# A change to a kernel

A Trainium2 kernel in Tile. Each change is traced through the code before it is run; then its result is given, and at the end why.

## The inputs

From the reference program:

~~~python
D_MODEL = 1024
BATCH = 1
SEQ = 2048
DEPTH = 1
CTX_LEN = 256
GRID_W = 64
MIX_WIDTH = 2 * D_MODEL
CONV_WIDTH = MIX_WIDTH // 2
SSM_WIDTH = MIX_WIDTH - CONV_WIDTH
CONV_TAPS = 31
CONV_PAD = CONV_TAPS // 2
SSM_GROUP = 16
SSM_GROUPS = SSM_WIDTH // SSM_GROUP
SSM_STATE = 64
DT_MIN = 1e-3
DT_MAX = 1e-1
EPS = 1e-6
IN_COLS = 3 * CONV_WIDTH + 2 * SSM_WIDTH
SPLITS = (CONV_WIDTH, 2 * CONV_WIDTH, 3 * CONV_WIDTH, 3 * CONV_WIDTH + SSM_WIDTH)
U_START = 3 * CONV_WIDTH
kernel_name = 'hybrid_conformer_s5_prefix_dit_layer'
_first_inputs = setup_inputs
_narrow_inputs = setup_inputs
~~~

The reference program's inputs, by name, type and shape:

~~~text
x: float32 [1, 2048, 1024]
c: float32 [1, 1024]
ctx: float32 [1, 256, 1024]
c_ctx: float32 [1024]
norm_g: float32 [1, 1024]
w_ada: float32 [1, 1024, 3072]
b_ada: float32 [1, 3072]
w_in: float32 [1, 1024, 5120]
conv_dw: float32 [1, 31, 1024]
conv_db: float32 [1, 1024]
conv_ln_g: float32 [1, 1024]
conv_ln_b: float32 [1, 1024]
ssm_a_re: float32 [1, 2, 64, 64]
ssm_a_im: float32 [1, 2, 64, 64]
ssm_log_dt: float32 [1, 2, 64]
ssm_b_re: float32 [1, 2, 64, 64, 16]
ssm_b_im: float32 [1, 2, 64, 64, 16]
ssm_c_re: float32 [1, 2, 64, 16, 64]
ssm_c_im: float32 [1, 2, 64, 16, 64]
ssm_d: float32 [1, 1024]
ssm_glu_w: float32 [1, 1024, 1024]
ssm_glu_b: float32 [1, 1024]
w_out: float32 [1, 2048, 1024]
final_g: float32 [1024]
~~~

## The kernel

This version passes the check below. Parts that the changes do not touch are left out, as marked.

~~~python
import math
from contextlib import ExitStack
import concourse.bass as bass
import concourse.tile as tile
from concourse import mybir
F32 = mybir.dt.float32
F32R = mybir.dt.float32r
I32 = mybir.dt.int32
AF = mybir.ActivationFunctionType
ALU = mybir.AluOpType
MUL, ADD, SUB = ALU.mult, ALU.add, ALU.subtract
P = 128
D = 1024
SEQ = 2048
CTX = 256
T = 8
NC_ = SEQ // T
NX = CTX // T
NCOL = NC_ + NX
KT = D // P
NB = SEQ // 512
GR = 64
GH = 16
TAPS = 31
PAD = TAPS // 2
GRIDW = 64
ROWS = SEQ // GRIDW
EPS = 1e-6
LN_QUARTER = ((), (0, 5, 8, 10), (0, 4, 7, 9), (0, 4, 7, 9))
H_LAST = (0, 2, 1, 3)
EARLY = 5
U_BEHIND = (1, 2, 4, 5, 6)
RATE = 4.8
GATES_AHEAD = 2
X_AT = (0, 3, 7, 9)
SQ_H = (0, 1)
MAGIC = 12582912.0
TWO_PI = 2.0 * math.pi
S_C, S_NG, S_BA, S_DW, S_DB, S_LG, S_LB, S_GB, S_D = 0, 16, 24, 48, 296, 304, 312, 320, 328
S_W = 344
C_ID, C_INV, C_POS, C_MASK, C_HPI, C_32, C_MAG = 0, 128, 256, 544, 560, 561, 562
C_W = 564
def _rsqrt(nc, pool, v, n, tag):
    it = pool.tile([P, n], I32, tag=f"{tag}i", name=f"{tag}i")
    y = pool.tile([P, n], I32, tag=f"{tag}y", name=f"{tag}y")
    p = pool.tile([P, n], F32, tag=f"{tag}p", name=f"{tag}p")
    nc.vector.tensor_scalar(it, v.bitcast(I32), 1, None, op0=ALU.logical_shift_right)
    nc.vector.tensor_scalar(y, it, -1.0, 1597463007.0, op0=MUL, op1=ADD)
    yf = y.bitcast(F32)
    for _ in range(3):
        nc.vector.scalar_tensor_tensor(p, yf, -0.5, yf, op0=MUL, op1=MUL)
        nc.vector.tensor_tensor(p, p, v, op=MUL)
        nc.vector.scalar_tensor_tensor(yf, p, 1.5, yf, op0=ADD, op1=MUL)
    return yf
class K:
    pass
def build(ctx: ExitStack, tc: tile.TileContext, ins: dict, out: bass.AP):
    nc = tc.nc
    DR = bass.MemoryType.DRAM
    PS = bass.MemoryType.PSUM
    const = ctx.enter_context(tc.tile_pool(name="const", bufs=1))
    dram = ctx.enter_context(tc.tile_pool(name="dram", bufs=1, space=DR))
    wp = ctx.enter_context(tc.tile_pool(name="wp", bufs=2))
    stage = ctx.enter_context(tc.tile_pool(name="stage", bufs=3))
    mm = ctx.enter_context(tc.tile_pool(name="mm", bufs=3, space=PS))
    parstack = ExitStack()
    par = parstack.enter_context(tc.tile_pool(name="par", bufs=1))
    u_d = [dram.tile([P, SEQ], F32, name=f"u_d{i}") for i in range(KT)]
    uc_d = [dram.tile([P, CTX], F32, name=f"uc_d{i}") for i in range(KT)]
    y_d = [dram.tile([P, SEQ], F32, name=f"y_d{i}") for i in range(KT)]
    sg_d = [dram.tile([P, SEQ], F32, name=f"sg_d{i}") for i in range(KT)]
    cg_d = [dram.tile([P, SEQ], F32, name=f"cg_d{i}") for i in range(KT)]
    cv_d = [dram.tile([P, SEQ], F32, name=f"cv_d{i}") for i in range(KT)]
    toe_d = [dram.tile([P, 240], F32, name=f"toe_d{i}") for i in range(GR // 4)]
    f_d = [dram.tile([P, 2, 4, P], F32, name=f"f_d{i}") for i in range(GR // 4)]
    gate_d = dram.tile([2, D], F32, name="gate_d")
    mix_d = [dram.tile([4, P, 16, P], F32, name=f"mix_d{i}") for i in range(NB)]
    cst = const.tile([P, C_W], F32, name="cst")
    nc.sync.dma_start(cst, ins["consts"])
    sml = const.tile([P, S_W], F32, name="sml")
# ... lines 81 to 86 left out
    lre = par.tile([P, GR, T], F32, name="lre")
    lim = par.tile([P, GR, T], F32, name="lim")
    mag8, frq, frh, frl, kbr, kbi = (par.tile([P, GR], F32, name=n)
                                     for n in ("mag8", "frq", "frh", "frl", "kbr", "kbi"))
    ada = const.tile([P, 16, 2], F32, name="ada")
    ga = const.tile([P, KT, 2], F32, name="ga")
# ... lines 93 to 97 left out
    def mm3(ps, wh, wl, rh, rl, first, end, link=False):
        i = nc.tensor.matmul(ps, wh, rh, start=first, stop=False)
        if (first or link) and last[0] is not None:
            tc.add_manual_dep(i.ins, last[0].ins.name, mybir.DependencyInfo(
                mybir.DependencyClass.NoSync, mybir.DependencyReason.DATA), reason="order")
        nc.tensor.matmul(ps, wh, rl, start=False, stop=False)
        last[0] = nc.tensor.matmul(ps, wl, rh, start=False, stop=end)
    hh, xraw = {}, {}
    vstack, tstack, xstack, hstack, pstack = (ExitStack() for _ in range(5))
    vp = vstack.enter_context(tc.tile_pool(name="vp", bufs=2))
    tp = tstack.enter_context(tc.tile_pool(name="toe", bufs=1))
    xbp = xstack.enter_context(tc.tile_pool(name="xb", bufs=2))
    hpool = {}
    for nb in (0, 1, 3):
        hpool[nb] = hstack.enter_context(tc.tile_pool(name=f"h{nb}", bufs=1, side="right"))
    tstack2 = ExitStack()
    gpp = tstack2.enter_context(tc.tile_pool(name="gpp", bufs=1, space=PS))
    nps = pstack.enter_context(tc.tile_pool(name="nps", bufs=2, space=PS))
    order = [None]
    def inorder(i):
        if order[0] is not None:
            tc.add_manual_dep(i.ins, order[0].ins.name, mybir.DependencyInfo(
                mybir.DependencyClass.NoSync, mybir.DependencyReason.DATA), reason="order")
        order[0] = i
    def load_x(nb):
        for k in range(KT):
            if nb == 2:
                xt = hpool[3].tile([P, 512], F32, tag=f"s{k}", name="xt")
            elif k < 7:
                xt = hpool[nb].tile([P, 512], F32, tag=f"s{8 + k}", name="xt")
            else:
                xt = xbp.tile([P, 512], F32, tag="x", bufs=6, name="xt")
            inorder(nc.sync.dma_start(xt, ins["x_t"][k * P:(k + 1) * P, nb * 512:(nb + 1) * 512]))
            xraw[k, nb] = xt
    def diag(rs, nt):
        dg = stage.tile([P, nt, P], F32, tag="sa", name="dg")
        st(dg, ident.unsqueeze(1).to_broadcast([P, nt, P]), float(D), rs.unsqueeze(2).to_broadcast([P, nt, P]),
           op0=MUL, op1=MUL)
        return dg
    def squares(xts, n, nb=None):
        if nb not in (2, 3):
            ss = nps.tile([P, n], F32, tag="ss", bufs=1, name="ss")
        for k in range(KT):
            if nb in SQ_H:
                sq = hpool[nb].tile([P, n], F32, tag=f"s{k}", name="sq")
            elif nb is not None and k == 0:
                sq = stage.tile([P, n], F32, tag="sa", name="sqa")
            else:
                sq = xbp.tile([P, n], F32, tag="sq", name="sq")
            act(sq, xts[k], AF.Square)
            if nb not in (2, 3):
                q = k % 4
                nc.tensor.matmul(ss[32 * q:32 * q + 32], inv[:, 0:32], sq, start=(k < 4), stop=(k >= 4),
                                 skip_group_check=True)
            elif k == 0:
                sc, one = sq, inv[:, 0:1]
            else:
                pt(sc, sc, sq, op=ADD)
        if nb not in (2, 3):
            sc, one = stage.tile([P, n], F32, tag="sa", name="ssc"), cst[:, C_32:C_32 + 1]
            act(sc, ss, AF.Copy)
        return sc, one
    def rms(tag, sums, n):
        nt = n // P
        sc, one = sums
        tm = nps.tile([P, nt], F32, tag="misc", bufs=1, name="sst")
        for i in range(nt):
            nc.tensor.matmul(tm[:, i:i + 1], sc[:, i * P:(i + 1) * P], one, start=True, stop=True)
        v = const.tile([P, nt], F32, tag="nv" + tag, name="nv")
        vs(v, tm, EPS, None, op0=ADD)
        rs = _rsqrt(nc, const, v, nt, "nr" + tag)
        rb = nps.tile([P, n], F32, tag="rb", name="rb")
        dg = diag(rs, nt)
        for i in range(nt):
            nc.tensor.matmul(rb[:, i * P:(i + 1) * P], inv, dg[:, i], start=True, stop=True)
        return rb
    def modulate(xts, rb, n, which, part_of):
        for k in range(KT):
            hi, lo = part_of(k)
            sh_ = ada[:, k, which:which + 1]
            st(xts[k], xts[k], ga[:, k, which:which + 1], rb, op0=MUL, op1=MUL)
            act(hi, xts[k], AF.Identity, bias=sh_)
            st(lo, xts[k], sh_, hi.bitcast(F32), op0=ADD, op1=SUB)
    def xs_of(nb):
        return [xraw[k, nb] for k in range(KT)]
    def part_of(nb):
        def f(k):
            hh[k, nb] = (hpool[nb].tile([P, 512], F32R, tag=f"s{2 * k}", name="hi"),
                         hpool[nb].tile([P, 512], F32R, tag=f"s{2 * k + 1}", name="lo"))
            return hh[k, nb]
        return f
    def weights(src, pool=wp, tag=""):
        raw = wp.tile([P, KT, P], F32, tag="wraw", bufs=1, name="wraw")
        nc.sync.dma_start(raw, src)
        return split(raw, pool, tag)
    def split(raw, pool=wp, tag=""):
        hi = pool.tile([P, KT, P], F32R, tag=f"whi{tag}", name="whi")
        lo = pool.tile([P, KT, P], F32R, tag=f"wlo{tag}", name="wlo")
        act(hi, raw, AF.Copy)
        pt(lo, raw, hi.bitcast(F32), op=SUB)
        return hi, lo
    def project(w, rhs, nb, ks=range(KT), ps=None):
        if ps is None:
            ps = mm.tile([P, 512], F32, tag="mm", name="ps")
        for k in ks:
            rh, rl = rhs[k, nb]
            mm3(ps, w[0][:, k], w[1][:, k], rh, rl, k == 0, k == KT - 1, k == ks[0])
        return ps
    def chain(m):
        tc.add_manual_dep(m.ins, last[0].ins.name, mybir.DependencyInfo(
            mybir.DependencyClass.NoSync, mybir.DependencyReason.DATA), reason="order")
    def w_in(ct):
        return weights(ins["w_in"][ct])
    late = K()
    def both(first, held, then):
        yield from first
        while held:
            yield glu(*held.pop())
        yield from then
    dlast = [None]
    def dv(i):
        if dlast[0] is not None:
            tc.add_manual_dep(i.ins, dlast[0].ins.name, mybir.DependencyInfo(
                mybir.DependencyClass.NoSync, mybir.DependencyReason.DATA), reason="order")
        dlast[0] = i
    def conv_tile(ct):
        v = vp.tile([P, SEQ], F32, tag="v", name="v")
        if ct < KT // 2:
            vq = v.rearrange("p (e c a) -> p a e c", e=2, a=T // 2)
            half = [v.rearrange("p (e r m) -> p e r m", e=2, m=GRIDW // 2)[:, e] for e in range(2)]
        else:
            vq = v.rearrange("p (c a e) -> p a e c", e=2, a=T // 2)
            half = [v.rearrange("p (m e w) -> p e m w", e=2, w=GRIDW)[:, e] for e in range(2)]
        return v, vq, half
    def glu_gate(vq, ps, nb):
        act(vq[:, nb], ps.rearrange("p (j c) -> p j c", j=2), AF.Sigmoid)
    def glu(vq, ps, nb):
        return vt(vq[:, nb], ps.rearrange("p (j c) -> p j c", j=2), vq[:, nb], op=MUL)
    def taps(ct, v, half):
        row = ct < KT // 2
        kw = sml[:, S_DW + TAPS * ct:S_DW + TAPS * (ct + 1)]
        M = GRIDW // 2 if row else ROWS // 2
        shp = [P, ROWS, M] if row else [P, M, GRIDW]
        q_shp = [P, ROWS, M + 1] if row else [P, M + 1, GRIDW]
        def at(t_, lo, hi):
            return t_[:, :, lo:hi] if row else t_[:, lo:hi, :]
        S_ = late.fir.tile(shp, F32, tag="S", name="fS")
        p_ = late.fps.tile(shp, F32, tag="P", name="fP")
        q_ = late.fir.tile(q_shp, F32, tag="Q", name="fQ")
        r_ = late.fps.tile(shp, F32, tag="R", name="fR")
        tap = (lambda j: kw[:, 2 * j + 15:2 * j + 16], lambda j: kw[:, 2 * j + 14:2 * j + 15],
               lambda j: comb[:, ct, j + 7:j + 8])
        act(p_, half[0], AF.Identity, scale=tap[0](0), bias=db[:, 0, ct:ct + 1])
        act(at(q_, 1, M + 1), half[1], AF.Copy, scale=tap[1](0))
        nc.gpsimd.memset(at(q_, 0, 1), 0.0)
        yield vt(S_, half[0], half[1], op=ADD)
        late.fr = act(r_, S_, AF.Identity, scale=tap[2](0), bias=db[:, 1, ct:ct + 1])
        todo = [(n, acc, src, o, j) for n, (acc, src, js, o) in enumerate((
            (p_, half[0], range(-7, 8), 0), (q_, half[1], range(-7, 9), 1), (r_, S_, range(-7, 9), 0)))
            for j in sorted(js, key=abs)[1:]]
        rank = {}
        for x in todo:
            rank.setdefault(x[0], []).append(x)
        for i in range(15):
            for n in range(3):
                if i < len(rank[n]):
                    n, acc, src, o, j = rank[n][i]
                    lo_, hi_ = max(-o, -j), min(M, M - j)
                    yield st(at(acc, lo_ + o, hi_ + o), at(src, lo_ + j, hi_ + j), tap[n](j),
                             at(acc, lo_ + o, hi_ + o), op0=MUL, op1=ADD)
        if row:
            y = [v.rearrange("p (a e r b) -> p e r b a", a=T // 2, e=2, r=ROWS)[:, e] for e in range(2)]
            tk = [t_.rearrange("p r (b a) -> p r b a", a=T // 2) for t_ in (p_, r_, S_)]
            qk = [q_[:, :, i:i + M].rearrange("p r (b a) -> p r b a", a=T // 2) for i in range(2)]
        else:
            y = [v.rearrange("p (j m e b) -> p e m b j", j=T, m=M, e=2)[:, e] for e in range(2)]
            tk = [t_.rearrange("p m (b j) -> p m b j", j=T) for t_ in (p_, r_, S_)]
            qk = [q_[:, i:i + M, :].rearrange("p m (b j) -> p m b j", j=T) for i in range(2)]
        yield vt(y[0], tk[0], qk[0], op=ADD)
        yield vt(S_, p_, at(q_, 1, M + 1), op=ADD)
        yield vt(y[1], tk[1], tk[2], op=SUB)
        nc.sync.dma_start(cv_d[ct], v)
    def b_load(q):
        bq = late.fir.tile([P, 2, 16, GH], F32, tag="bq", name="bq")
        for i, nm in enumerate(("b_re", "b_im")):
            nc.sync.dma_start(bq[:, i], ins[nm][:, 16 * q:16 * q + 16, :])
        return bq
    def bbar(q, bq):
        g_ = slice(16 * q, 16 * q + 16)
        shp = [P, 16, GH]
        bb = late.fir.tile([P, 33, GH], F32, tag="bb", name="bb")
        tb = stage.tile(shp, F32, tag="sa", name="tb")
        bbr, bbn = bb[:, 0:16], bb[:, 16:32]
        nc.gpsimd.memset(bb[:, 32], 0.0)
        a, b = (t_[:, g_].unsqueeze(2).to_broadcast(shp) for t_ in (br, bi))
        dv(vt(bbr, bq[:, 0], a, op=MUL))
        dv(vt(tb, bq[:, 1], b, op=MUL))
        dv(vt(bbr, bbr, tb, op=SUB))
        dv(vt(bbn, bq[:, 0], b, op=MUL))
        dv(vt(tb, bq[:, 1], a, op=MUL))
        dv(st(bbn, bbn, -1.0, tb, op0=MUL, op1=SUB))
        return bb
    def toeplitz():
        for b4 in range(GR // 4):
            g0 = 4 * b4
            cc = late.fir.tile([P, 2, 4, GH], F32, tag="cc", bufs=2, name="cc")
            for i, nm in enumerate(("c_re", "c_im")):
                nc.sync.dma_start(cc[:, i], ins[nm][:, g0:g0 + 4, :])
            if b4 % 4 == 0:
                bq = b_load(b4 // 4)
            fs, sums = [], []
            for h in range(2):
                ff = tp.tile([P, 2, 2, T, GH], F32, tag="ff", bufs=2, name="ff")
                shp = [P, 2, T, GH]
                g_ = slice(g0 + 2 * h, g0 + 2 * h + 2)
                cr, ci = (cc[:, i, 2 * h:2 * h + 2].unsqueeze(2).to_broadcast(shp) for i in range(2))
                lr_, li_ = (l[:, g_].unsqueeze(3).to_broadcast(shp) for l in (lre, lim))
                for i, (p, q, op) in enumerate(((lr_, li_, SUB), (li_, lr_, ADD))):
                    pp = late.fir.tile(shp, F32, tag="pp", bufs=4, name="pp")
                    pt(ff[:, i], cr, p, op=MUL)
                    pt(pp, ci, q, op=MUL)
                    sums.append((ff[:, i], pp, op))
                fs.append(ff)
            yield
            if b4 % 4 == 0:
                bb = bbar(b4 // 4, bq)
            yield
            for f_, pp, op in sums:
                dv(vt(f_, f_, pp, op=op))
            for h in range(2):
                nc.sync.dma_start(f_d[b4][:, :, 2 * h:2 * h + 2], fs[h].rearrange("p i g j h -> p i g (j h)"))
            yield
            tz = gpp.tile([P, 512], F32, tag="g", name="tz")[:, 0:2 * P].rearrange("p (d q) -> p d q", d=2)
            first = True
            for d in range(2):
                for i in range(2):
                    for pr, par in ((0, 0), (0, 1), (1, 0), (1, 1)):
                        sl = slice(64 * par, 64 * par + 64)
                        q4, n = 2 * pr + par, 16 * i + 4 * (b4 % 4) + 2 * pr + d
                        m = nc.tensor.matmul(tz[32 * q4:32 * q4 + 32, d],
                                             bb[sl, n:n + 2, :].rearrange("p g h -> p (g h)"),
                                             fs[pr][sl, i, d].rearrange("p j h -> p (j h)"),
                                             start=(i == 0), stop=(i == 1), skip_group_check=True)
                        if first:
                            chain(m)
                        first = False
            last[0] = m
            yield
            tzs = late.fir.tile([P, 240], F32, tag="tzs", name="tzs")
            act(tzs[:, 0:128], tz[:, 1], AF.Copy)
            act(tzs[:, 128:240], tz[:, 0, 16:128], AF.Copy)
            dv(vt(tzs[:, 112:128], tzs[:, 112:128], tz[:, 0, 0:16], op=ADD))
            dv(st(tzs[:, 112:128], mask, sml[:, S_D + b4:S_D + b4 + 1], tzs[:, 112:128], op0=MUL, op1=ADD))
            nc.sync.dma_start(toe_d[b4], tzs)
    def scan_in(ct, w, nbs):
        for nb in nbs:
            ps = project(w, hh, nb)
            us = stage.tile([P, 512], F32, tag="sa", name="us")
            act(us.rearrange("p (j c) -> p j c", j=2)[:, ::-1], ps.rearrange("p (j c) -> p j c", j=2), AF.Copy)
            nc.sync.dma_start(u_d[ct][:, (NB - 1 - nb) * 512:(NB - nb) * 512], us)
    def scan_in_ctx(ct, w):
        ps = mm.tile([P, CTX], F32, tag="mm", name="psc")
        for k in range(KT):
            mm3(ps, w[0][:, k], w[1][:, k], late.hch[:, k], late.hcl[:, k], k == 0, k == KT - 1)
        us = late.sp.tile([P, CTX], F32, tag="usc", bufs=4, name="usc")
        act(us.rearrange("p (j c) -> p j c", j=T)[:, ::-1], ps.rearrange("p (j c) -> p j c", j=T), AF.Copy)
        nc.sync.dma_start(uc_d[ct], us)
    gates = [(16 + ct, cg_d[ct]) for ct in range(KT)] + [(32 + ct, sg_d[ct]) for ct in range(KT)]
    def gate_tile(w, dst, nbs):
        for nb in nbs:
            ps = project(w, hh, nb)
            gs = stage.tile([P, 512], F32, tag="sa", name="gs")
            act(gs, ps, AF.Silu)
            nc.sync.dma_start(dst[:, nb * 512:(nb + 1) * 512], gs)
    def gate_tiles():
        for ct, dst in gates[:-2]:
            w = w_in(ct)
            for nb in range(NB):
                yield gate_tile(w, dst, (nb,))
        ws = [w_in(ct) for ct, _ in gates[-2:]]
        for nb in H_LAST:
            for w, (_, dst) in zip(ws, gates[-2:]):
                yield gate_tile(w, dst, (nb,))
    with tc.tile_pool(name="wa", bufs=4, side="right") as wap, \
            tc.tile_pool(name="st", bufs=1, side="right") as sp:
        are = sp.tile([P, GR], F32, name="are")
        aim = sp.tile([P, GR], F32, name="aim")
        ldt = sp.tile([P, GR], F32, name="ldt")
        inorder(nc.sync.dma_start(are, ins["a_re"]))
        inorder(nc.sync.dma_start(aim, ins["a_im"]))
        for d in range(2):
            inorder(nc.sync.dma_start(ldt[64 * d:64 * d + 64], ins["log_dt"][d:d + 1, :].broadcast_to([64, GR])))
        cxs = []
        for i in range(4):
            cr = xbp.tile([P, 2, CTX], F32, tag="x", bufs=6, name="cr")
# ... lines 393 to 395 left out
        for h in (1, 0):
            for k in range(KT):
                for c in range(2):
                    wa = hpool[3 if h else 1].tile([P, 512], F32, tag=f"s{2 * k + c}", name="wa")
# ... lines 400 to 403 left out
        for i, ct in enumerate([*range(24, 32), 8, 0, 24]):
            wa = wap.tile([P, KT, P], F32, tag="wa", name="wuc")
# ... lines 406 to 410 left out
        late.sp = sp
        sil = sp.tile([P, KT, 32], F32, name="sil")
# ... lines 413 to 415 left out
        def sm(dt=F32, tag=None):
            cnt[0] += 1
            return sp.tile([P, GR], dt, tag=tag or f"sm{cnt[0]}", name=f"sm{cnt[0]}")
# ... lines 419 to 440 left out
        vt(xr, are, dt_, op=MUL)
# ... lines 442 to 477 left out
        IH = 1.2734375
        IL = T / TWO_PI - IH
# ... lines 480 to 498 left out
        br = tp.tile([P, GR], F32, name="br")
        bi = tp.tile([P, GR], F32, name="bi")
        vt(den, are, are, op=MUL)
# ... lines 502 to 504 left out
        vt(br, lr1, are, op=MUL)
# ... lines 506 to 508 left out
        vt(bi, li, are, op=MUL)
# ... lines 510 to 527 left out
        for h in (1, 0):
            adps = (nps if h else mm).tile([P, 512], F32, tag="misc" if h else "mm", bufs=1 if h else 3, name="adps")
            for k in range(KT):
                for c in range(2):
                    nc.tensor.matmul(adps[32 * c:32 * c + 32], sil[:, k], was[h, k, c],
                                     start=(k == 0), stop=(k == KT - 1), skip_group_check=True)
            adc = stage.tile([64, 512], F32, tag="sa", name="adc")
            act(adc, adps[0:64], AF.Copy)
            adt = nps.tile([P, 4, 64], F32, tag="misc", bufs=1, name="adt")
# ... lines 537 to 546 left out
        late.hch = vp.tile([P, KT, CTX], F32R, tag="v", name="hch")
        late.hcl = vp.tile([P, KT, CTX], F32R, tag="v", name="hcl")
        modulate(cxs, rbc, CTX, 1, lambda k: (late.hch[:, k], late.hcl[:, k]))
        rbs = {0: rms("x", sums, 512)}
        def ctx_in(cts):
            for ct in cts:
                scan_in_ctx(ct, w0 if ct == 0 else split(uws[ct]))
        def modulated(nb):
            modulate(xs_of(nb), rbs[nb], 512, 0, part_of(nb))
            if nb + 1 < NB:
                rbs[nb + 1] = rms("x", squares(xs_of(nb + 1), 512, nb + 1), 512)
# ... lines 558 to 560 left out
        pw = [tp.tile([P, GR, T], F32, tag="ff", bufs=2, name="pw") for i in range(2)]
        tw = sp.tile([P, GR, 4], F32, name="tw")
# ... lines 563 to 584 left out
        db = vp.tile([P, 2, KT], F32, tag="db", bufs=1, name="db")
        comb = vp.tile([P, KT, 16], F32, tag="comb", bufs=1, name="comb")
# ... lines 587 to 594 left out
        wu = vp.tile([P, 2, KT, P], F32R, tag="v", name="wu")
        act(wu[:, 0], uws[10], AF.Copy)
        pt(wu[:, 1], uws[10], wu[:, 0].bitcast(F32), op=SUB)
    hpool[2] = hstack.enter_context(tc.tile_pool(name="h2", bufs=1, side="right", reuse_waits="tile"))
    silg = const.tile([P, KT], F32, name="silg")
    act(silg, sml[:, S_C:S_C + 16:2], AF.Silu)
    def gate_rows(k):
        for c in range(2):
            r = 64 * (k % 2) + 32 * c
            wg = stage.tile([P, 512], F32, tag="sa", name="wag")
            nc.sync.dma_start(wg, ins["w_ada"][k * P:(k + 1) * P, 2048 + c * 512:2560 + c * 512])
            nc.tensor.matmul(gps[r:r + 1], silg[:, k:k + 1], wg, start=(k < 2), stop=(k >= KT - 2),
                             skip_group_check=True)
    modulated(2)
    modulated(3)
    gps = gpp.tile([P, 512], F32, tag="g", name="gps")
# ... lines 611 to 617 left out
    def gate_out():
        for i in range(2):
            for c in range(2):
                gr = stage.tile([1, 512], F32, tag="sa", name="gr")
                g_ = act(gr, gps[64 * i + 32 * c:64 * i + 32 * c + 1], AF.Copy)
                tc.add_manual_dep(g_.ins, late.fr.ins.name, mybir.DependencyInfo(
                    mybir.DependencyClass.NoSync, mybir.DependencyReason.DATA), reason="order")
                nc.sync.dma_start(gate_d[i:i + 1, c * 512:(c + 1) * 512], gr)
    xstack.close()
    pstack.close()
    with tstack, tc.tile_pool(name="fir", bufs=1, reuse_waits="tile") as late.fir, \
            tc.tile_pool(name="firps", bufs=1, space=PS, reuse_waits="tile") as late.fps:
        late.fr, late.gated = None, False
        toe = toeplitz()
        fir, held, due = [taps(0, v, half)], [], [0.0]
        def drain():
            for i in fir[0]:
                dv(i)
        def beside():
# ... lines 637 to 640 left out
            for m in (n // 2, n - n // 2):
                for _ in range(m):
                    i = next(fir[0], None)
                    if i is None:
                        break
                    dv(i)
                while held:
                    dv(glu(*held.pop()))
            if late.fr is not None and not late.gated:
                late.gated = True
                gate_out()
        u = 1
        for i in range(1, KT):
# ... lines 654 to 668 left out
            for nb in range(NB):
                ps = project(w, hh, nb)
                beside()
                held.append((vq, ps, nb))
            before = fir[0]
            due[0] = 0.0
            fir[0] = both(before, held, taps(i, v, half))
        for _ in toe:
            pass
        tiles = gate_tiles()
# ... lines 679 to 689 left out
    with tc.tile_pool(name="ss", bufs=2, reuse_waits="tile") as s2p, tc.tile_pool(name="ss1", bufs=1, reuse_waits="tile") as s1p, \
            tc.tile_pool(name="ssps", bufs=1, space=PS, reuse_waits="tile") as sps:
        G = 2
        NBL = GR // G
        shp = [P, G, T, GH]
        KBs, blk = {}, {}
        def load(b):
            k = blk[b] = K()
            k.U = s2p.tile([P, G, NX + NC_ + NX], F32, tag="U", bufs=3, name="U")
# ... lines 699 to 705 left out
            if b % 2 == 0:
                B_ = [s1p.tile([P, 4, GH], F32, tag=f"B{i}", name=f"B{i}") for i in range(2)]
                for t_, nm in zip(B_, ("b_re", "b_im")):
                    nc.sync.dma_start(t_, ins[nm][:, G * b:G * b + 4, :])
                KBs[b // 2] = B_
        def load_out(b):
            k = blk[b]
            h2 = slice((b % 2) * G, (b % 2) * G + G)
            k.F = s2p.tile([P, 2, G, P], F32, tag="F", name="F")
            nc.sync.dma_start(k.F, f_d[b // 2][:, :, h2])
            k.M = s2p.tile([P, G, P], F32, tag="M", name="M")
            for g in range(G):
                gg = G * b + g
                tv = toe_d[gg // 4][32 * (gg % 4):32 * (gg % 4) + GH]
                nc.sync.dma_start(k.M[:, g], bass.AP(tv.tensor, tv.offset, [[GH, T], [240, GH], [1, P]]))
        def inputs(b):
# ... lines 722 to 724 left out
            if b % 2 == 0:
                B_ = KBs[b // 2]
                KB = KBs[b // 2] = [s2p.tile([P, 4, GH], F32, tag=f"KB{i}", name=f"KB{i}") for i in range(2)]
                kt = s1p.tile([P, 4, GH], F32, tag="kt", name="kt")
# ... lines 729 to 736 left out
            KB = KBs[b // 2]
            l = [t_[:, gs_].unsqueeze(3).to_broadcast(shp) for t_ in (lre, lim)]
            a = [t_[:, h2].unsqueeze(2).to_broadcast(shp) for t_ in KB]
            X = [s1p.tile(shp, F32, tag=f"X{i}", name=f"X{i}") for i in range(2)]
            xp = s1p.tile(shp, F32, tag="xp", name="xp")
# ... lines 742 to 747 left out
            et = mm.tile([P, G, 2, P], F32, tag="mm", name="et")
            for g in range(G):
                for i in range(2):
                    m = nc.tensor.transpose(et[:, g, i], X[i][:, g].rearrange("p j h -> p (j h)"), ident)
                    if g == 0 and i == 0:
                        chain(m)
            last[0] = m
            k = blk[b]
            k.E = s1p.tile([P, G, 2, P], F32, tag="E", name="E")
            late.e = act(k.E, et, AF.Copy)
        def frame(b):
            g0, k = G * b, blk[b]
            sn = k.sn = s2p.tile([P, G, NCOL], F32, tag="sn", name="sn")
            cs = k.cs = s2p.tile([P, G, NCOL], F32, tag="cs", name="cs")
# ... lines 762 to 770 left out
        def chunk_states(b):
            k = blk[b]
            S = sps.tile([P, 3, 512], F32, tag="S", name="S")
# ... lines 774 to 776 left out
            for d in range(2):
                for i in range(2):
                    o = (2 * d + i) * NCOL
                    c0 = 0
                    while c0 < NCOL:
                        c1 = min(NCOL, (o + c0) // 512 * 512 + 512 - o)
                        for g in range(G):
                            h_ = slice(64 * g, 64 * g + 64)
                            first = m is None
                            m = nc.tensor.matmul(Sf[h_, o + c0:o + c1], k.E[:, d, i, h_], seq[g][d][:, c0:c1],
                                                 start=True, stop=True, skip_group_check=True)
                            if first:
                                chain(m)
# ... lines 790 to 793 left out
        def turn_in(b):
            k = blk[b]
            tt = k.tt = [s1p.tile([P, G, NCOL], F32, tag=f"t{i}", name=f"t{i}") for i in range(4)]
            vt(tt[0], k.Sr, k.cs, op=MUL)
            vt(tt[1], k.Si, k.sn, op=MUL)
            vt(tt[2], k.Sr, k.sn, op=MUL)
            vt(tt[3], k.Si, k.cs, op=MUL)
            vt(tt[0], tt[0], tt[1], op=ADD)
            vt(tt[2], tt[2], tt[3], op=SUB)
        def recur(b):
            g0, k, tt = G * b, blk[b], blk[b].tt
            L = NCOL - 1
# ... lines 806 to 812 left out
            H = k.H = [s1p.tile([P, G, NC_], F32, tag=f"H{i}", name=f"H{i}") for i in range(2)]
# ... lines 814 to 819 left out
        def readout(b):
            k = blk.pop(b)
            Y = sps.tile([P, G, 512], F32, tag="Y", name="Y")[:, :, 0:NC_]
            for g in range(G):
                m = nc.tensor.matmul(Y[:, g], k.M[:, g], k.U[:, g, NX:NCOL], start=True, stop=False,
                                     skip_group_check=True)
                if g == 0:
                    chain(m)
            for i in range(2):
                for d in range(2):
                    for g in range(G):
                        h_ = slice(64 * g, 64 * g + 64)
                        hs = k.H[i][h_, d, ::-1] if d else k.H[i][h_, d]
                        m = nc.tensor.matmul(Y[:, g], k.F[h_, i, d], hs, start=False, stop=(i == 1 and d == 1),
                                             skip_group_check=True)
            last[0] = m
            ys = s1p.tile([P, G, NC_], F32, tag="ys", name="ys")
# ... lines 837 to 841 left out
        late.ys = {}
# ... lines 843 to 870 left out
    rpool = [ystack.enter_context(tc.tile_pool(name=n, bufs=1, side="right", reuse_waits="tile"))
             for n in ("y0", "gw0", "gw1", "y1")]
    mrp = ctx.enter_context(tc.tile_pool(name="mr", bufs=2, reuse_waits="tile"))
    lp = ctx.enter_context(tc.tile_pool(name="lx", bufs=1, reuse_waits="tile"))
    lps = ctx.enter_context(tc.tile_pool(name="lnps", bufs=1, space=PS, reuse_waits="tile"))
    ops = ctx.enter_context(tc.tile_pool(name="ops", bufs=3, space=PS, reuse_waits="tile"))
    gp = ystack.enter_context(tc.tile_pool(name="gl", bufs=2, reuse_waits="tile"))
    yy = {}
    def slot(i, shape, name):
        return [rpool[i // 4].tile(shape, F32R, tag=f"{n}{i}", name=name + n) for n in ("h", "l")]
    def mixed(nb, k):
        return mix_d[nb].rearrange("t p k q -> p t k q")[:, :, k, :]
    def part(hi, lo, raw, src, eng=vt):
        nc.sync.dma_start(raw, src)
        act(hi, raw, AF.Copy)
        eng(lo, raw, hi.bitcast(F32), op=SUB)
    fixed, tail = [False], {}
    def seq(e, i):
        if fixed[0]:
            if e in tail:
                behind(i, tail[e])
            tail[e] = i
        return i
    def behind(i, j):
        tc.add_manual_dep(i.ins, j.ins.name, mybir.DependencyInfo(
            mybir.DependencyClass.NoSync, mybir.DependencyReason.DATA), reason="order")
    def ld(dst, src_):
        return seq("SP", nc.sync.dma_start(dst, src_))
    def ac(*a_, **k_):
        return seq("ACT", act(*a_, **k_))
    def ve(*a_, **k_):
        return seq("DVE", vt(*a_, **k_))
    y2s = {}
    def y_load(nb, p):
        y2 = y2s[nb, p] = mrp.tile([P, 2, 512], F32, tag="mr", name="y2")
        for i in range(2):
            ld(y2[:, i], y_d[2 * p + i][:, nb * 512:(nb + 1) * 512])
    def places(nb, p):
        hi2, lo2 = slot((12 if nb % 2 else 0) + p, [P, 2, 512], "y")
        for i in range(2):
            yy[2 * p + i, nb] = (hi2[:, i], lo2[:, i])
        return hi2, lo2
    def gelu(y_, hi, lo):
        g_ = ac(y_, y_, AF.Gelu_apprx_tanh)
        ac(hi, y_, AF.Copy)
        ve(lo, y_, hi.bitcast(F32), op=SUB)
        return g_
    def activated(nb, p):
        gelu(y2s.pop((nb, p)), *places(nb, p))
    def layer_norm(nb):
        sl = slice(nb * 512, nb * 512 + 512)
        xs = []
        for ct in range(KT):
            if ct % 2 == 0:
                x2 = wp.tile([P, 2, 512], F32, tag="whi" if ct < 4 else "wlo", name="lx")
            ld(x2[:, ct % 2], cv_d[ct][:, sl])
            xs.append(x2[:, ct % 2])
        sm_ = lp.tile([P, 512], F32, tag="ls", name="lsum")
# ... lines 929 to 932 left out
        mu = lps.tile([P, 512], F32, tag="mu", name="mu")
        m = last[0] = chained(nc.tensor.matmul(mu, inv, sm_, start=True, stop=True))
        sq_ = lp.tile([P, 512], F32, tag="ls", name="lsq")
        for ct in range(KT):
# ... lines 937 to 939 left out
            else:
                s_ = stage.tile([P, 512], F32, tag="sa", name="ls")
# ... lines 942 to 944 left out
        va = lps.tile([P, 4], F32, tag="va", name="va")
        for i in range(4):
            m = nc.tensor.matmul(va[:, i:i + 1], sq_[:, i * P:(i + 1) * P], inv[:, 0:1], start=True, stop=True)
            if i == 0:
                chain(m)
        last[0] = m
        vv = const.tile([P, 4], F32, tag="nvx", name="vv")
# ... lines 952 to 954 left out
        def gate(p):
            gt = wp.tile([P, 2, 512], F32, tag="wraw", bufs=1, name="lg")
            for i in range(2):
                ld(gt[:, i], cg_d[2 * p + i][:, sl])
            return gt
        gt = gate(0)
        yield
        rb = lps.tile([P, 512], F32, tag="mu", name="rb")
        for i in range(4):
            m = nc.tensor.matmul(rb[:, i * P:(i + 1) * P], inv, dg[:, i], start=True, stop=True)
            if i == 0:
                chain(m)
# ... lines 967 to 982 left out
    def chained(m):
        chain(m)
        return m
    wo, wr = {}, {}
    def w_load(i):
        k = (i + 8) % 16
        wr[i] = wp.tile([P, 1024], F32, tag="whi" if i // 2 % 2 else "wlo", name="wor")
        ld(wr[i], ins["w_out"][k * P:(k + 1) * P, :])
    def w_split(i):
        raw = wr.pop(i)
        hi, lo = wo[(i + 8) % 16] = slot(i, [P, 1024], "wo")
        ac(hi, raw, AF.Copy)
        ve(lo, raw, hi.bitcast(F32), op=SUB)
    def mix_in(t_, hf):
        mr = mrp.tile([P, 8, P], F32, tag="mr", name="mr")
        ld(mr, mix_d[t_ // 4][t_ % 4][:, 8 * hf:8 * hf + 8])
        return mr
    def split_mix(mr, hf):
        mh = lp.tile([P, 8, P], F32R, tag=f"lx{2 * hf + 1}", name="mh")
        ml = lp.tile([P, 8, P], F32R, tag=f"lx{2 * hf}", name="ml")
        ac(mh, mr, AF.Copy)
        ve(ml, mr, mh.bitcast(F32), op=SUB)
        return mh, ml
    gw, lns = [], [layer_norm(nb) for nb in range(NB)]
    gts, yfs = {}, {}
    def gate_in(n):
        gts[n] = gp.tile([P, 512], F32, tag="gg", bufs=3, name="gg")
        ld(gts[n], sg_d[n % KT][:, n // KT * 512:(n // KT + 1) * 512])
    def gate_y(n):
        yf = yfs[n] = gp.tile([P, 512], F32, tag="yf", bufs=3, name="yf")
        hi, lo = yy[n % KT, n // KT]
        ve(yf, hi.bitcast(F32), lo.bitcast(F32), op=ADD)
        ve(yf, yf, gts.pop(n), op=MUL)
    def gated(n, ps):
        nb, ct = n // KT, n % KT
        sg = gp.tile([P, 512], F32, tag="gsg", name="gsg")
        ac(sg, ps, AF.Sigmoid, bias=sml[:, S_GB + ct:S_GB + ct + 1])
        yf = yfs.pop(n)
        ve(yf, yf, sg, op=MUL)
        ld(mixed(nb, KT + ct), yf.rearrange("p (t q) -> p t q", q=P))
    gbc = lp.tile([P, 1024], F32, name="gbc")
    mrs, ms = [None, None], {}
    def bias_in(src_):
        late.row = wp.tile([P, 1024], F32, tag="wraw", bufs=1, name="grow")
        ld(late.row, src_.broadcast_to([P, 1024]))
    def bias_add():
        ve(gbc, gbc, late.row, op=ADD)
    def ln():
        next(lns[0])
# ... lines 1032 to 1045 left out
    aside[24] += [bias_add, lambda: bias_in(ins["b_gate"])]
    aside[25] += [lambda: ms.__setitem__(1, split_mix(mrs[0], 1)), lambda: ms.__setitem__(0, split_mix(mrs[1], 0))]
    aside[26] += [bias_add]
    for n, todo in ((24, (0, 1)), (25, (2,)), (26, (3, 4)), (27, (5, 6)), (28, (7,)), (29, (8,)), (30, (9, 10)),
                    (31, (11, 12, 13, 14, 15))):
        for i in todo:
            aside[n].append(lambda i=i: w_split(i))
            if i + 4 < 16:
                aside[n].append(lambda i=i: w_load(i + 4))
    aside[27].append(lambda: mrs.__setitem__(0, mix_in(1, 1)))
    aside[28].append(lambda: mrs.__setitem__(1, mix_in(1, 0)))
    raws = [rpool[0].tile([P, 2, 512], F32, tag=f"l{p + 1}", name="yr") for p in range(3)]
    raws.append(wp.tile([P, 2, 512], F32, tag="wraw", bufs=1, name="yr"))
    for k in range(KT - 1):
        nc.sync.dma_start(raws[k // 2][:, k % 2], y_d[k][:, 0:512])
    for p in range(3):
        behind(gelu(raws[p], *places(0, p)), late.ys[NBL - 3] if p else late.e)
    hi2, lo2 = places(0, 3)
    behind(gelu(raws[3][:, 0], hi2[:, 0], lo2[:, 0]), late.ys[NBL - 3])
    for ct in range(KT):
        hi, lo = slot(4 + ct, [P, KT, P], "gw")
        raw = rpool[3].tile([P, KT, P], F32, tag=f"{'hl'[ct % 2]}{12 + ct // 2}", name="gwr")
        part(hi, lo, raw, ins["glu_w"][ct])
        gw.append((hi, lo))
    pss = [(mm if ct < 3 else ops).tile([P, 512], F32, tag="mm", name="ps") for ct in range(EARLY)]
    for ct in range(EARLY):
        project(gw[ct], yy, 0, range(KT - 1), pss[ct])
    nc.sync.dma_start(raws[3][:, 1], y_d[KT - 1][:, 0:512])
    fixed[0] = True
    for n in range(3):
        gate_in(n)
    y_load(1, 0)
    y_load(1, 1)
    gate_y(0)
    gate_in(3)
    gate_y(1)
    gelu(raws[3][:, 1], hi2[:, 1], lo2[:, 1])
    for p in range(2):
        activated(1, p)
        y_load(1, p + 2)
    for n in range(NB * KT):
        ct, nb = n % KT, n // KT
        if n < EARLY:
            ps = project(gw[ct], yy, nb, [KT - 1], pss[ct])
        else:
            ps = project(gw[ct], yy, nb, ps=(mm if n % 2 else ops).tile([P, 512], F32, tag="mm", name="ps"))
        if n + 4 < NB * KT:
            gate_in(n + 4)
        gated(n, ps)
        if n + 2 < NB * KT:
            gate_y(n + 2)
        for f in aside[n]:
            f()
    fixed[0] = False
    ystack.close()
    with tc.tile_pool(name="op", bufs=2, reuse_waits="tile") as op:
        ov = out.rearrange("(c j) d -> j c d", j=T)
        xv = ins["x"].rearrange("(c j) d -> j c d", j=T)
        def row(t_):
            return t_ // 2, slice((t_ % 2) * P, (t_ % 2 + 1) * P)
        def evacuate(i, cs_, ps, xt, sq):
            n = cs_.stop - cs_.start
            tm = stage.tile([P, 512], F32, tag="sa", name="tm")[:, 0:n]
            vt(tm, ps, gbc[:, cs_], op=MUL)
            vt(xt[:, cs_], tm, xt[:, cs_], op=ADD)
            act(tm, xt[:, cs_], AF.Square, accum_out=sq[:, i:i + 1])
        def finish(t_, cols, xt, sq):
            for i in range(2, len(cols)):
                vt(sq[:, 0:1], sq[:, 0:1], sq[:, i - 1:i], op=ADD)
            vt(sq[:, 0:1], sq[:, 0:1], sq[:, len(cols) - 1:len(cols)], op=ADD)
            vs(sq[:, 0:1], sq[:, 0:1], 1.0 / D, EPS, op0=MUL, op1=ADD)
            rs = _rsqrt(nc, op, sq[:, 0:1], 1, "ors")
            if t_ < 15:
                st(xt, xt, rs, fg, op0=MUL, op1=MUL)
                nc.sync.dma_start(ov[row(t_)[0], row(t_)[1], :], xt)
                return
            act(xt[:, 0:512], late.gx[:, 0:512], AF.Identity, scale=rs)
            vs(xt[:, 512:1024], late.gx[:, 512:1024], rs, None, op0=MUL)
            nc.scalar.dma_start(ov[row(t_)[0], row(t_)[1], 0:512], xt[:, 0:512])
            nc.sync.dma_start(ov[row(t_)[0], row(t_)[1], 512:1024], xt[:, 512:1024])
        fg = op.tile([P, 1024], F32, bufs=1, name="fg")
        nc.sync.dma_start(fg, ins["final_g"].broadcast_to([P, 1024]))
        for t_ in range(16):
            pool = mm if t_ % 2 == 0 else ops
            cols = [slice(0, 512), slice(512, 1024)] if t_ < 15 else [slice(0, 512), slice(512, 768), slice(768, 1024)]
            pss = [pool.tile([P, 512], F32, tag="mm", name="pso")[:, 0:c.stop - c.start] for c in cols]
            xt = op.tile([P, 1024], F32, tag="ox", name="ox")
            nc.sync.dma_start(xt, xv[row(t_)[0], row(t_)[1], :])
            sq = op.tile([P, 3], F32, tag="osq", name="osq")
            parts = {}
            def product(k8, i):
                mh, ml = parts[k8]
                for k in range(8):
                    w = wo[8 * k8 + k]
                    mm3(pss[i], mh[:, k], ml[:, k], w[0][:, cols[i]], w[1][:, cols[i]],
                        k8 == 1 and k == 0, k8 == 0 and k == 7, k == 0)
            for k8 in (1, 0):
                if t_ == 0:
                    parts[k8] = ms[k8]
                else:
                    parts[k8] = split_mix(mrs[1 - k8], k8)
                if 0 < t_ < 15:
                    mrs[1 - k8] = mix_in(t_ + 1, k8)
                if t_ < 15:
                    for i in range(2):
                        product(k8, i)
                        if k8 == 0:
                            evacuate(i, cols[i], pss[i], xt, sq)
                        if t_ < 12 and 4 * (t_ % 4) + 2 * (1 - k8) + i in LN_QUARTER[t_ // 4 + 1]:
                            next(lns[t_ // 4 + 1])
            if t_ == 15:
                for i in range(3):
                    product(1, i)
                    product(0, i)
                    evacuate(i, cols[i], pss[i], xt, sq)
                    if i == 0:
                        late.gx = wp.tile([P, 1024], F32, tag="wraw", bufs=1, name="gx")
                    vt(late.gx[:, cols[i]], xt[:, cols[i]], fg[:, cols[i]], op=MUL)
            finish(t_, cols, xt, sq)
_INS = ['x', 'x_t', 'ctx_t', 'w_ada', 'w_in', 'glu_w', 'w_out', 'final_g', 'b_gate', 'a_re', 'a_im', 'log_dt',
        'b_re', 'b_im', 'c_re', 'c_im', 'smalls', 'consts']
def _layout(i):
    import numpy as np
    def chan(v, n):
        return np.asarray(v).reshape(n, P).T
    a = {}
    a['x'] = np.asarray(i['x'])[0]
    a['x_t'] = np.asarray(i['x'])[0].reshape(NC_, T, D).transpose(2, 1, 0).reshape(D, SEQ)
    a['ctx_t'] = np.asarray(i['ctx'])[0].reshape(NX, T, D).transpose(2, 1, 0).reshape(D, CTX)
    a['w_ada'] = np.asarray(i['w_ada'])[0]
    a['w_in'] = np.asarray(i['w_in'])[0].reshape(KT, P, 40, P).transpose(2, 1, 0, 3)
    a['glu_w'] = np.asarray(i['ssm_glu_w'])[0].reshape(KT, P, KT, P).transpose(2, 1, 0, 3)
    a['w_out'] = np.asarray(i['w_out'])[0]
    a['final_g'] = np.asarray(i['final_g']).reshape(1, D)
    a['b_gate'] = np.asarray(i['b_ada'])[:, 2 * D:]
    for n in ('re', 'im'):
        a['a_' + n] = np.asarray(i['ssm_a_' + n])[0].reshape(2, GR // 2, 2, 64).transpose(2, 3, 1, 0).reshape(P, GR)
        a['b_' + n] = (np.asarray(i['ssm_b_' + n])[0].reshape(2, GR // 2, 2, 64, GH).transpose(2, 3, 1, 0, 4)
                       .reshape(P, GR, GH))
        a['c_' + n] = (np.asarray(i['ssm_c_' + n])[0].reshape(2, GR // 2, 2, GH, 64).transpose(2, 4, 1, 0, 3)
                       .reshape(P, GR, GH))
    a['log_dt'] = np.asarray(i['ssm_log_dt'])[0].reshape(2, GR // 2, 2).transpose(2, 1, 0).reshape(2, GR)
    sml = np.zeros((P, S_W), np.float32)
    sml[:, S_C:S_C + 16:2] = chan(i['c'], 8)
    sml[:, S_C + 1:S_C + 16:2] = chan(i['c_ctx'], 8)
    sml[:, S_NG:S_NG + 8] = chan(i['norm_g'], 8)
    sml[:, S_BA:S_BA + 24] = chan(i['b_ada'], 24)
    sml[:, S_DW:S_DW + 248] = np.asarray(i['conv_dw'])[0].reshape(TAPS, KT, P).transpose(2, 1, 0).reshape(P, 248)
    sml[:, S_DB:S_DB + 8] = chan(i['conv_db'], 8)
    sml[:, S_LG:S_LG + 8] = chan(i['conv_ln_g'], 8)
    sml[:, S_LB:S_LB + 8] = chan(i['conv_ln_b'], 8)
    sml[:, S_GB:S_GB + 8] = chan(i['ssm_glu_b'], 8)
    sd = np.asarray(i['ssm_d']).reshape(16, 4, GH)
    for q in range(4):
        sml[32 * q:32 * q + GH, S_D:S_D + 16] = sd[:, q].T
    a['smalls'] = sml
    cst = np.zeros((P, C_W), np.float32)
    cst[:, C_ID:C_ID + P] = np.eye(P)
    cst[:, C_INV:C_INV + P] = 1.0 / D
    cst[:, C_POS:C_POS + NCOL] = np.arange(NCOL) - NX
    for q in range(4):
        cst[32 * q:32 * q + GH, C_MASK:C_MASK + GH] = np.eye(GH)
    cst[:, C_HPI] = math.pi / 2
    cst[:, C_32] = 1.0 / 32
    cst[:, C_MAG], cst[:, C_MAG + 1] = MAGIC, -MAGIC
    a['consts'] = cst
    return {k: np.ascontiguousarray(v) for k, v in a.items()}
def kernel(**inputs):
    import numpy as np
    import concourse.bacc as bacc
    from concourse.bass_utils import run_bass_kernel_spmd
    nc = bacc.Bacc("TRN2", target_bir_lowering=False, num_devices=1)
    lay = _layout(inputs)
    arrays, ins = {}, {}
    for name in _INS:
        arr = lay[name]
        arrays[f"in_{name}"] = arr
        ins[name] = nc.dram_tensor(f"in_{name}", arr.shape, mybir.dt.from_np(arr.dtype), kind="ExternalInput").ap()
    out = nc.dram_tensor("out_0", (SEQ, D), F32, kind="ExternalOutput").ap()
    with tile.TileContext(nc, schedule_with_timeline_sim=True) as tc, ExitStack() as ctx:
        build(ctx, tc, ins, out)
    r = run_bass_kernel_spmd(nc, [arrays], core_ids=[0])
    return r.results[0]["out_0"].reshape(1, SEQ, D)
~~~

## The check

Each version is built for the chip and then run in the instruction-level simulator with its race detector on. The run must end, and the outputs must be finite and agree with the reference within bounds. A version can fail by a data race, a semaphore race, a deadlock, NaN or inf, wrong values, a read of memory that it has not written, or a refusal by the build. The simulator fills memory that was never written with NaN and refuses most reads of bytes that still belong to an earlier tile. Tile gives a tile its slot at its first write; tiles of one tag take their slots in the order in which the code first writes them, while other ready work may be reordered; a deadlock over slots is found when the kernel is built. The race detector takes semaphore waits and drains, with what follows from them, as order. Queue order serves between TensorE's matmuls and transposes, except in the row-tile case below; on another engine it does not order a compute instruction's write after an earlier compute instruction's read, whatever the distance. It also counts as data races, when nothing orders them, two engines on one PSUM bank and 32-partition quadrant, reads included; two matmuls from different row tiles of one tiling mode into one bank and quadrant; and two Pool instructions in which different Q7 cores both read or both write the same 16 partitions, the cores being counted from each operand's start partition. A wait on an engine's compute instruction covers its earlier compute instructions. Most reads of SBUF or PSUM bytes last written under another tensor's name are refused, padding included.

## Change 1, to the kernel above

~~~diff
--- before.py
+++ after.py
@@ -286,7 +286,7 @@
         g_ = slice(16 * q, 16 * q + 16)
         shp = [P, 16, GH]
         bb = late.fir.tile([P, 33, GH], F32, tag="bb", name="bb")
-        tb = stage.tile(shp, F32, tag="sa", name="tb")
+        tb = late.fir.tile(shp, F32, tag="tb", name="tb")
         bbr, bbn = bb[:, 0:16], bb[:, 16:32]
         nc.gpsimd.memset(bb[:, 32], 0.0)
         a, b = (t_[:, g_].unsqueeze(2).to_broadcast(shp) for t_ in (br, bi))
@@ -1146,9 +1146,16 @@
                     parts[k8] = split_mix(mrs[1 - k8], k8)
                 if 0 < t_ < 15:
                     mrs[1 - k8] = mix_in(t_ + 1, k8)
+                if t_ == 0 and k8 == 0:
+                    for k in range(8):
+                        for i in range(2):
+                            w = wo[k]
+                            mm3(pss[i], ms[0][0][:, k], ms[0][1][:, k], w[0][:, cols[i]], w[1][:, cols[i]],
+                                False, k == 7, True)
                 if t_ < 15:
                     for i in range(2):
-                        product(k8, i)
+                        if t_ > 0 or k8 == 1:
+                            product(k8, i)
                         if k8 == 0:
                             evacuate(i, cols[i], pss[i], xt, sq)
                         if t_ < 12 and 4 * (t_ % 4) + 2 * (1 - k8) + i in LN_QUARTER[t_ // 4 + 1]:
~~~

### Trace

1. The diff, hunk by hunk.
   - In `bbar`, `tb` ([P,16,16] F32, 1024 bytes per partition) leaves `stage` tag `sa` (three slots) for `late.fir`, new tag `tb`, one slot.
   - In the output loop, a block guarded by `t_ == 0 and k8 == 0` issues 16 `mm3` calls on `pss[0]` and `pss[1]`, with k outer and i inner and `link=True`.
   - The old `product(k8, i)` is skipped only for that case. `evacuate` and the `next(lns[...])` calls stay.

2. Does `tb` fit? The pools open beside `fir` are summed in bytes:
   - `wp`: 5·4096 = 20480. `stage`: 3·2048 = 6144. `par`: 4096 + 6·256 = 5632.
   - `vp`: 2·8192 + 64 + 512 = 16960. `toe`: two `ff` of 2048 plus `br` and `bi` = 4608.
   - Four h pools of 16·2048 = 131072.
   - `fir` before: S 4096, Q 4352, bq 2048, bb 2112, cc 1024, pp 4096, tzs 960 = 18688.
   - `const`: cst 2256, sml 1376, ada 128, ga 64, about 300 of small tiles = about 4124.
   
   The sum is 207708, and 208732 with `tb`. The Trainium skill's SBUF page puts usable space near 208 KiB, which is 212992. About 4.2 KB remains. Lines 81 to 86 and 93 to 97 are left out and could hold a small const tile; nothing printed shows a large one. `xb` is closed by `xstack.close()` before `fir` opens, so it does not count.

3. Who writes `tb` before it is read? `dv(vt(tb, bq[:, 1], b, op=MUL))` fills all 256 elements, and then `vt(bbr, bbr, tb, op=SUB)` reads them. The second multiply fills it again before the `st`. Every byte has an owner under the new name.

4. Could the single slot lock? `bbar` runs at b4 = 0, 4, 8 and 12. The second `tb` needs the release of the first, whose last reader is the final `st(bbn, ...)` of the first call. All six DVE instructions stand in the `dv` chain, so that reader precedes the next writer. The write also awaits old `xb` users in those bytes, at the latest `modulated(3)`, which needs nothing from `fir`. Other `fir` tiles carry the same kind of wait. Leaving `sa` removes a claimant from that rotation, so no new wait arises there.

5. Hunk 2, first trips. At t_=0, k8=1, `product(1,0)` starts `pss[0]` with k=0 (`k8 == 1 and k == 0`), and LN index 0 is in `(0, 5, 8, 10)`, so `next(lns[1])` runs. `product(1,1)` starts `pss[1]`. Neither group stops, as `k8 == 0 and k == 7` is false. At k8=0 the block takes `wo[0]`, with i=0 then 1, first=False, end=False. A middle trip, k=4, does the same with `wo[4]`. The last, k=7, has end=True for both. Each `mm3` puts stop on its third matmul only. Each bank gets 8 products of the second half, exactly those of `wo[8 * 0 + k]`.

6. Does interleaving two open groups lose sums? `pss` holds two tiles of `mm`, each [P,512] F32 = 2048 bytes, one bank each. The Trainium skill's PSUM page says that a first matmul clears bits over its own bank only. The new calls carry `start=False` throughout, so no bits are cleared.

7. Are operands ready and legal? `parts[0] = ms[0]` is the same pair, set in `aside[25]`; the block reads `ms[0][0][:, k]` as F32R stationary and `w[...]` [P,512] as moving, as `product` did. `wo[3..7]` come from `w_split(11..15)` in `aside[31]`, before this loop.

8. Order edges: `link=True` puts each `mm3` behind `last[0]`, the third matmul of the preceding call, also TensorE and earlier in the code. The edges only point back; no cycle forms among them. LN indices for k8=0 are 2 and 3, neither in the tuple, so no LN matmul was meant to fall between the products.

9. Evacuation: `vt(tm, ps, gbc...)` on `pss[0]` now comes after both groups in code, and Tile makes it wait for that tile's last matmul. If it overlaps the final `pss[1]` matmul, the banks differ. `split_mix` at t_=1 rewrites the `lx` slots only after their readers release them. All matmuls of the output loop use 128 rows, so no row-tile pair appears there.

10. Names: does the block's `k`, `i` or `w` disturb a closure? `product` binds its own `k` and `w`, and `for i in range(2)` rebinds `i` before use. The printed generators bind their own names.

11. Weighing: no step ends in a fault. The riskiest new access is the alternating accumulation into `pss[0]` and `pss[1]`, closed by the separate `mm` tiles and the `False` passed as `first`. The `tb` slot is closed by the `dv` chain and the byte sum. The forecast is a pass, the remaining doubt being unprinted allocations.

Verdict before the run: it passes the check (chance of passing: 93 in 100).

### Result

The version passed the check.

## Why change 1 passed

A near version deadlocked:

~~~text
DeadlockException: Deadlock detected!
Tile bb_2538 (needed by I-2540, InstMemset from kernel.py::291) is waiting for a slot of tag 'bb' (without tag= or offset=, a tile's tag is its name) of pool 'fir' (bufs=1); all of that tag's slots are held by bb_1809.
Tile bq_2491 (needed by I-2492, InstDMACopy from kernel.py::283) is waiting for a slot of tag 'bq' (without tag= or offset=, a tile's tag is its name) of pool 'fir' (bufs=1); all of that tag's slots are held by bq_1742.
[cut]
~~~

From that version to this one:

~~~diff
--- before.py
+++ after.py
@@ -287,5 +287,5 @@
         shp = [P, 16, GH]
         bb = late.fir.tile([P, 33, GH], F32, tag="bb", name="bb")
-        tb = late.fir.tile(shp, F32, tag="pp", bufs=4, name="tb")
+        tb = late.fir.tile(shp, F32, tag="tb", name="tb")
         bbr, bbn = bb[:, 0:16], bb[:, 16:32]
         nc.gpsimd.memset(bb[:, 32], 0.0)
~~~

The place most likely to break is the slot for `tb`. In each `toeplitz` round the two `h` passes write four tiles by `pt(pp, ci, q, op=MUL)`, and tag `pp` has `bufs=4`. Their readers, `dv(vt(f_, f_, pp, op=op))`, come after `bbar` in the code, and `dv` chains them behind all six of its Vector instructions. `tb` must therefore get a slot while all four `pp` tiles are live. `tb = late.fir.tile(shp, F32, tag="tb", name="tb")` gives it one of its own. That slot's earlier readers stand further back in the same chain, so it always comes free.

The near version took `tag="pp", bufs=4`. There `tb` was the fifth tile. It waited for a `pp` slot whose reader was chained behind `tb`'s own write: a cycle at the first `bbar`.

The message shown names only `bb_2538` behind `bb_1809` and `bq_2491` behind `bq_1742`. These are likely the next quarter's tiles, waiting on the first quarter's, whose later readers never ran (only the first multiply of `bbar` stands ahead of `tb`'s write in the `dv` chain); the `pp` wait likely falls in the cut part. The rule comes from the code's `dv` edges and Tile's slot rule.

The other hunk only interleaves two sums. They sit in separate PSUM banks, every new call passes `False` as `first`, and `stop` comes at k == 7.

On a chip. No chip run of this version is shown, and a pass in the simulator leaves that open.

The trace in hindsight. The forecast was right. Step 4 decided it: one `tb` slot, released by a reader earlier in the `dv` chain. It did not weigh the four live `pp` tiles, the hazard that the near version shows, but its reason covers the tag actually used. The byte sums of step 2 recount to 207708 and 208732, leaving about 4,100 bytes. Steps 5 to 9 hold on a recount: 16 calls, LN indices 0 to 3 with only 0 taken, `wo[3]` to `wo[7]` from `w_split(11)` to `w_split(15)`. Step 2 rested on left-out lines for small const tiles, and step 4 on a guess that `tb` lands in old `xb` bytes. The pass settles that the space suffices and that no slot cycle exists; where `tb` lands stays open.

To carry over. When a scratch tile moves to another tag, count that tag's tiles still live at its first write, and check whether manual order edges put their last readers behind the instruction that needs the slot.
